# A change to a kernel

A Trainium2 kernel in raw Bass. Each change is traced through the code before it is run; then its result is given, and at the end why.

## The inputs

From the reference program:

~~~python
D_MODEL = 1024
BATCH = 1
SEQ = 512
DEPTH = 2
N_MEM = 256
GROUP_WIDTH = 512
D_MIX = 4 * GROUP_WIDTH
NORM_EPS = 1e-6
RET_HEADS = 4
RET_HEAD_DIM = 128
RET_CHUNK = 128
ROPE_BASE = 10000.0
SSD_HEADS = 8
SSD_HEAD_DIM = 64
SSD_GROUPS = 2
SSD_STATE = 128
SSD_CONV = 4
SSD_CHUNK = 128
SSD_BC = SSD_GROUPS * SSD_STATE
SSD_CONV_DIM = GROUP_WIDTH + 2 * SSD_BC
SSD_NORM_GROUP = GROUP_WIDTH // SSD_GROUPS
DT_MIN = 1e-3
DT_MAX = 1e-1
A_INIT_MIN = 1.0
A_INIT_MAX = 16.0
SB_HEADS = 4
SB_HEAD_DIM = 128
SB_BLOCK = 128
MEM_HEADS = 4
MEM_HEAD_DIM = 128
IN_SIZES = (GROUP_WIDTH, GROUP_WIDTH, GROUP_WIDTH, GROUP_WIDTH,
            SSD_CONV_DIM, GROUP_WIDTH, SSD_HEADS,
            GROUP_WIDTH, GROUP_WIDTH, GROUP_WIDTH, GROUP_WIDTH,
            GROUP_WIDTH, GROUP_WIDTH)
D_IN = sum(IN_SIZES)
D_FF = 2816
D_POOL = 256
POOL_WINDOWS = (2, 4, 8, 16)
POOL_GROUP = D_POOL // len(POOL_WINDOWS)
D_CONV = 256
CONV_WIDTH = 3
NA_HEADS = 8
NA_HEAD_DIM = 64
GRID_W = 64
def setup_inputs(seed=0):
    out = dict(first_inputs(seed))
    for name, value in second_inputs(seed + 1).items():
        if name != "x":
            out[name + "_2"] = value
    return out
def setup_inputs(seed=0):
    import zlib
    import numpy as np
    out = dict(_drawn_inputs(seed))
    spreads = {}
    factors = {'d_skip': 4.763,
     'ssd_norm_g': 3.315,
     'mem_norm_g': 8.0,
     'pool_scale_2': 2.943,
     'rpb_2': 8.0}
    for name, (base, spread) in spreads.items():
        noise = np.random.default_rng([zlib.crc32(name.encode()), seed]).standard_normal(out[name].shape)
        drawn = base * np.exp(spread * noise) if base else spread * noise
        out[name] = jnp.asarray(drawn.astype(out[name].dtype))
    for name, factor in factors.items():
        out[name] = (out[name] * factor).astype(out[name].dtype)
    return out
~~~

## The kernel

This version passes the check below. Parts that the changes do not touch are left out, as marked.

~~~python
from contextlib import ExitStack
import numpy as np
import concourse.bass as bass
from concourse import mybir
F32 = mybir.dt.float32
F32R = mybir.dt.float32r
ALU = mybir.AluOpType
ACT = mybir.ActivationFunctionType
AX = mybir.AxisListType
P = 128
DEPTH = 2
SEQ = 512
# ... lines 13 to 18 left out
HD = 128
# ... lines 20 to 22 left out
LN_EPS = 1e-5
ALPHA = (2.0 * DEPTH) ** 0.25
SCALE = HD ** -0.5
# ... lines 26 to 28 left out
BC = 512
# ... lines 30 to 39 left out
LOG_G = np.log(1.0 - 2.0 ** (-5.0 - np.arange(HEADS, dtype=np.float32))).astype(np.float32)
RET_DECAY = [float(x) for x in np.exp(np.float32(P) * LOG_G)]
PRE_G, POST_G, MEM_G, SSD_G, DT_B, A_LOG, D_SKIP = 0, 1024, 2048, 3072, 3584, 3592, 3600
ROW1 = 3608
def constants():
    f = np.float32
    i = np.arange(P)
    inv = f(10000.0) ** (-np.arange(0, HD, 2, dtype=f) / f(HD))
    ang = np.arange(SEQ, dtype=f)[:, None] * inv[None, :].astype(f)
    cos, sin = np.cos(ang).T, np.sin(ang).T
    rot = np.zeros((P, P), f)
    rot[i[64:], i[:64]] = -1.0
    rot[i[:64], i[64:]] = 1.0
    rel = (i[None, :] - i[:, None]).astype(f)
    intra = np.stack([np.where(rel >= 0, np.exp(np.maximum(rel, 0) * g), 0) * f(SCALE) for g in LOG_G], 1)
    xi = np.stack([np.broadcast_to(np.exp((i + 1).astype(f) * g), (P, P)) for g in LOG_G], 1)
# ... lines 56 to 62 stand in the diff
    }
    cl = i // NA_R
    def mask(qb, kb):
        c, k = 16 * qb + cl[:, None], 16 * kb + cl[None, :]
        lo = np.clip(c - 8, 0, GRID_W - 16)
        return np.where((k >= lo) & (k < lo + 16), 0, NEG)
    masks = np.stack([mask(0, 0), mask(2, 1), mask(1, 1), mask(1, 2), mask(3, 3)], 1)
    assert (mask(0, 1) == mask(1, 2)).all() and (mask(3, 2) == mask(2, 1)).all() and (mask(2, 2) == mask(1, 1)).all()
    sel = np.zeros((P, NA_R, P))
    for k in range(NA_R):
        sel[k - i % NA_R + 7, k, i] = 1.0
    pool = np.zeros((P, 4, 4, 144))
    t = np.arange(SEQ)
    for g, w in enumerate((2, 4, 8, 16)):
        lo, hi = np.clip(t - w // 2, 0, SEQ), np.clip(t - w // 2 + w, 0, SEQ)
        m = ((t[:, None] >= lo[None]) & (t[:, None] < hi[None])) / (hi - lo)[None].astype(f) - np.eye(SEQ)
# ... lines 79 to 86 left out
    at, out = 0, {}
# ... lines 88 to 91 left out
def build(nc, x_in, mem_in, stream, const0, const1, const2, rows1, conv1, w_dt, ln_rows, pool_w, cols2, rpb, sel_in, out):
    c0, c1, c2, _ = constants()
    _, N0 = columns(c0)
# ... lines 95 to 97 left out
    with ctx:
        def sb(name, shape, dt=F32, on=ctx):
            return on.enter_context(nc.sbuf_tensor(name, shape, dt))
        def sem(name):
            return ctx.enter_context(nc.semaphore(name))
# ... lines 103 to 114 left out
        one = ExitStack()
# ... lines 116 to 121 left out
        fA = sb("fA", [P, 4, 512], on=one)
# ... lines 123 to 131 left out
        small = sb("small", [P, 12, 32], on=one)
        with ExitStack() as over:
            sA = sb("sA", [P, 2048], on=over)
            sB = sb("sB", [P, 2048], on=over)
# ... lines 136 to 150 left out
        h_hi = sb("h_hi", [P, 12, SEQ], F32R, on=two)
        h_lo = sb("h_lo", [P, 12, SEQ], F32R, on=two)
# ... lines 153 to 162 left out
        def c1v(name):
            a, b = at1[name]
            return cst[:, a:b]
# ... lines 166 to 168 left out
        I = ident[:, 0:P]
        G = ctx.enter_context(nc.psum_tensor("G", [P, 4, 512], F32))
        A = ctx.enter_context(nc.psum_tensor("A", [P, 4, 512], F32))
# ... lines 172 to 176 left out
        g_free = [sem(f"g_free{i}") for i in range(4)]
# ... lines 178 to 187 left out
        landed = {n: sem(n) for n in "row_in conv_in wdt_in mem_in ln_in poolw_in col2_in rpb_in sel_in shift_in".split()}
        def param(eng, l, name, k=1, per=1):
            eng.wait_ge(landed[name], l * (16 * per) + 16 * k)
        for n in ("layer_begun layer_left perm_hi perm_lo row_used ln_bias ln_std ln_gain y_scaled x_added rs_in rs_out act_chain dve_chain "
                  "tr_src tr_done tr_hi tr_lo "
                  "ff_s ff_h ff_hi ff_lo half_done "
# ... lines 194 to 200 stand in the diff
            st(n)
        S = stage
        nums = [s.num for s in S.values()]
        STAGES = range(nums[0], nums[-1] + 1)
        assert nums == list(STAGES)
        def bcast(ap, shape):
# ... lines 207 to 211 left out
        def _(sp):
# ... lines 213 to 216 left out
                    sp.dma_start(raw[:, s, :, :].rearrange("p k n -> p (k n)"),
                                 stream[bass.ds(2 * m + s, 1)].rearrange("o p n -> (o p) n")).then_inc(raw_in[s], 16)
        @block.tensor
        def _(pe):
            mm = nc.tensor.matmul
# ... lines 222 to 232 stand in the diff
                        for e, emit in enumerate(emits):
                            for k in range(nk):
                                last = emit(c + k, w_hi[:, s, k, :], w_lo[:, s, k, :],
                                            b == 0 and k == 0 and e == 0, b == len(kbs) - 1 and k == nk - 1)
                        if n == 3:
                            last.then_inc(blk_used, 1)
                        elif b == len(kbs) - 1:
                            last.then_inc(g_done[bank], 1)
                        if n == len(jobs) - 1:
                            Pos.off += 1
                            c += nk
# ... lines 244 to 251 stand in the diff
                    pe.wait_ge(g_free[bank], Pos.ubase + Pos.u + 1)
            def feat(bank, hi, lo, col, n=SEQ, dst=None):
                o = G[:, bank, 0:n]
                def emit(c, wh, wl, start, stop):
                    a = wh[:, col:col + P]
                    mm(o, a, hi[:, c, 0:n], start=start, stop=False)
                    mm(o, a, lo[:, c, 0:n], start=False, stop=False)
                    return mm(o, wl[:, col:col + P], hi[:, c, 0:n], start=False, stop=stop)
                return emit
            def tok(bank, hi, lo, tile, col=0, n=BC, at=0, own_start=True):
                o = G[:, bank, at:at + n]
                def emit(c, wh, wl, start, stop):
                    a, b = hi[:, c, tile * P:tile * P + P], lo[:, c, tile * P:tile * P + P]
                    k = dict(skip_group_check=True) if n < BC else {}
                    mm(o, a, wh[:, col:col + n], start=start and own_start, stop=False, **k)
                    mm(o, a, wl[:, col:col + n], start=False, stop=False, **k)
                    return mm(o, b, wh[:, col:col + n], start=False, stop=stop, **k)
                return emit
# ... lines 270 to 282 left out
            def transposes(src, tiles, groups):
                for t in range(tiles):
                    for g in range(groups):
                        if N.tr >= 4:
                            pe.wait_ge(S["tr_lo"], N.tr - 3)
                        pe.wait_ge(S["tr_src"], N.src + t + 1)
# ... lines 289 to 319 left out
            def retention():
# ... lines 321 to 335 left out
                for c in range(TILES):
# ... lines 337 to 352 left out
                    for h in range(HEADS):
                        last = mm(A[:, 1, h * P:h * P + P], xn[:, 0, h * P:h * P + P], tA[:, c, h * P:h * P + P],
                                  start=True, stop=(c == 0))
                        if c:
                            last = mm(A[:, 1, h * P:h * P + P], sA[:, h * 512 + c * P:h * 512 + c * P + P],
# ... lines 358 to 360 left out
                finished(gate)
            SB_AT = (0, 512, 1024, 896)
            def stick():
                results_read()
                gate = gate_steps()
# ... lines 366 to 390 stand in the diff
                    if h:
                        pe.wait_ge(S["s_pvu"], h)
                    for j in range(4):
                        for i in range(j + 1):
                            last = mm(A[:, 3, j * P:j * P + P], sA[:, SB_AT[i] + (j - i) * P:SB_AT[i] + (j - i + 1) * P],
                                      tA[:, i, h * P:h * P + P], start=(i == 0), stop=(i == j))
                    last.then_inc(S["s_pv"], 1)
                finished(gate)
            def ssd():
                pe.wait_ge(S["wdt_l"], 1)
                for k in range(8):
                    o = A[0:8, 3, :]
                    mm(o, wdt_hi[:, k, :], xT_hi[:, k, :], start=(k == 0), stop=False)
                    mm(o, wdt_hi[:, k, :], xT_lo[:, k, :], start=False, stop=False)
                    last = mm(o, wdt_lo[:, k, :], xT_hi[:, k, :], start=False, stop=(k == 7))
# ... lines 406 to 408 left out
                for t in range(TILES):
                    last = nc.tensor.transpose(A[:, 2, 8 * t:8 * t + 8], xn[0:8, 1, 512 + t * P:512 + t * P + P],
                                               ident[0:8, 0:8])
                last.then_inc(S["dt_t"], 1)
                feat4()
# ... lines 414 to 420 stand in the diff
                for c in range(TILES):
                    if c >= 2:
                        pe.wait_ge(S["x_tc"], 2 * (c - 1))
                    b = c % 2
                    for i in range(4):
                        nc.tensor.transpose(A[:, b, i * P:i * P + P], fA[:, i, c * P:c * P + P], I)
                    for i in range(2):
# ... lines 428 to 431 left out
                        last = nc.tensor.transpose(A[:, 2, i * P:i * P + P], fB[:, i, c * P:c * P + P], I)
# ... lines 433 to 499 left out
            def ffn():
                for n, (units, downs) in enumerate(FF_HALVES):
                    base_pair, base_off, base_u = Pos.pair, Pos.off, Pos.u
                    assert base_off % 2 == 0
                    ub = Pos.ubase
                    with pe.Fori(0, units) as u:
# ... lines 506 to 515 stand in the diff
                for k in range(NA_R):
                    if k >= 4:
                        pe.wait_ge(S["b_gc"], k - 3)
                    mm(A[:, k % 4, 0:248], sel[0:15, k * P:k * P + P], work[0:15, 0:248],
                       start=True, stop=True).then_inc(S["b_g"], 1)
                pe.wait_ge(S["b_gc"], NA_R)
            def pool_mixer():
# ... lines 523 to 534 left out
                for ch in range(2):
                    pe.wait_ge(S["p_tc"], ch + 1)
                    mm(A[:, 2 + ch, :], poolw[:, ch, :], y2tmp(ch), start=True, stop=True).then_inc(S["p_y"], 1)
# ... lines 538 to 612 left out
        def _(act):
            fn = nc.scalar.activation
            for i in range(4):
                act.sem_inc(g_free[i], 1)
# ... lines 617 to 619 left out
            class N:
                tr, ch, rs, ff = 0, 0, 0, 0
            def link(ins):
                N.ch += 1
                ins.then_inc(S["act_chain"], 1)
                act.wait_ge(S["act_chain"], N.ch)
            def split(nk=KB):
# ... lines 627 to 629 left out
                fn(w_hi[:, s, 0:nk, :], raw[:, s, 0:nk, :], ACT.Copy).then_inc(hi_done, 1)
                Pos.off += 1
            def unit(evac, nxt):
                if nxt:
                    split(nxt[0])
                evac()
                for nk in nxt[1:]:
                    split(nk)
                Pos.u += 1
                Pos.end += len(nxt)
            def done(bank):
                if bank < 3:
# ... lines 642 to 652 stand in the diff
                Pos.u, Pos.end = Pos.u + 1, Pos.end + 1
            def tr_hi(dst, tiles, groups):
                for t in range(tiles):
                    for g in range(groups):
                        act.wait_ge(S["tr_done"], N.tr + 1)
                        fn(dst[:, 4 * g:4 * g + 4, t * P:t * P + P], A[:, N.tr % 4, :].rearrange("p (c t) -> p c t", c=4),
                           ACT.Copy).then_inc(S["tr_hi"], 1)
                        N.tr += 1
            def rsqrt(n, at=0):
# ... lines 662 to 664 left out
                link(fn(rs_t[:, at:at + n], rs_v[:, at:at + n], ACT.Ln))
                fn(rs_r[:, at:at + n], rs_t[:, at:at + n], ACT.Exp, scale=-0.5).then_inc(S["rs_out"], 1)
            def layer_norm(i):
                for a in (0, 2):
                    rsqrt(2, a)
                    act.wait_ge(S["ln_bias"], 2 * i + a // 2 + 1)
                    for t in (a, a + 1):
                        fn(x[:, t, :], x[:, t, :], ACT.Identity, scale=rs_r[:, t:t + 1],
                           bias=nmx[:, 0, t:t + 1]).then_inc(S["ln_std"], 1)
            def mem_attention():
                for q in range(TILES):
# ... lines 676 to 678 left out
                    act.wait_ge(S["m_log"], q + 1)
                    if q:
                        act.wait_ge(S["m_pt"], q)
                    for h in range(HEADS):
                        fn(sA[:, h * 256:h * 256 + 256], A[:, h // 2, (h % 2) * 256:(h % 2) * 256 + 256], ACT.Exp,
                           bias=small[:, 0, h:h + 1], scale=SCALE, accum_out=small[:, 1, h:h + 1]).then_inc(S["m_p"], 1)
# ... lines 685 to 698 stand in the diff
                    for b in range(4):
                        act.wait_ge(g_free[b], Pos.ubase + Pos.u + 2)
                        fn(buf[:, b, :], buf[:, b, :], ACT.Silu).then_inc(S["conv_silu"], 1)
                return go
            def ssd():
                unit(silu_conv(fA), (4, 4))
                act.preload_act_table_set(LN_EXP)
                param(act, Pos.l, "row_in")
                fn(small[:, 11, 0:8], row[:, A_LOG:A_LOG + 8], ACT.Exp).then_inc(S["dt_al"], 1)
                act.wait_ge(S["dt_ab"], 1)
                link(fn(small[:, 1, :], small[:, 1, :], ACT.Exp, scale=-1.0))
                fn(small[:, 1, :], small[:, 1, :], ACT.Ln, bias=1.0).then_inc(S["dt_ln"], 1)
                unit(silu_conv(fB), (4, 4))
                act.preload_act_table_set(LN_EXP)
                act.wait_ge(S["dt_sub"], 1)
                fn(small[:, 6, :], small[:, 4, :], ACT.Exp).then_inc(S["dt_ex"], 1)
                fn(small[:, 7, :], small[:, 5, :], ACT.Exp).then_inc(S["dt_ex"], 1)
                fn(small[:, 8, :], small[:, 9, :], ACT.Exp).then_inc(S["dt_ex"], 1)
                for c in range(TILES):
                    if c == 2:
                        split()
                    if c == 3:
                        gate_out()
                        act.preload_act_table_set(LN_EXP)
                    act.wait_ge(S["d_t"], c + 1)
                    fn(sB[:, 0:1024], sB[:, 0:1024], ACT.Exp).then_inc(S["d_e"], 1)
            def mixer_out(nxt):
# ... lines 726 to 731 stand in the diff
            with act.Fori(0, DEPTH) as l:
                Pos.l = l
                Pos.pair, Pos.off, Pos.end, Pos.ubase, Pos.u = l * (BLOCK1 // 2), 0, 2, l * UNITS1, 0
                N.tr, N.ch, N.rs = 0, 0, 0
                split()
                split()
# ... lines 738 to 742 left out
                unit(evac4(lambda b: mk[:, b, :], src=lambda b: G[:, b, 0:N_MEM]), K2)
                unit(evac4(lambda b: tA[:, b // 2, (b % 2) * 256:(b % 2) * 256 + 256], src=lambda b: G[:, b, 0:256]), K2)
                tr_hi(xT_hi, 4, 2)
                unit(evac4(lambda b: fA[:, b, :]), K2)
                mem_attention()
                mixer_out(K2)
                unit(evac4(lambda b: fA[:, b, :]), K2)
                unit(evac4(lambda b: fB[:, b, :]), K2)
                unit(evac4(lambda b: tA[:, b, :]), K2)
                split()
# ... lines 753 to 759 stand in the diff
                param(act, Pos.l, "wdt_in")
                fn(wdt_hi[:, :, :], wdt[:, :, :], ACT.Copy).then_inc(S["wdt_h"], 1)
                mixer_out(K2)
                ssd()
                rsqrt(8)
# ... lines 765 to 768 left out
            def ffn(nxt):
                for n, (units, downs) in enumerate(FF_HALVES):
                    base_pair, base_off, base_u, ub = Pos.pair, Pos.off, Pos.u, Pos.ubase
                    c0 = N.ff
                    with act.Fori(0, units) as u:
# ... lines 774 to 776 left out
                        for i in range(2):
                            done(i)
                            act.wait_ge(g_free[2 + i], ub + u + (base_u + 1))
                            fn(work[:, i * 512:i * 512 + 512], G[:, i, :], ACT.Silu).then_inc(g_free[i], 1)
                        for i in range(2):
                            act.wait_ge(g_free[2 + i], ub + u + (base_u + 2))
                            fn(h_hi[:, bass.ds(2 * u + i, 1), :].rearrange("p o n -> p (o n)"),
                               work[:, 1024 + i * 512:1536 + i * 512], ACT.Copy).then_inc(S["ff_hi"], 1)
# ... lines 785 to 791 left out
            with act.Fori(0, DEPTH) as l:
# ... lines 793 to 803 left out
                for k in range(NA_R):
                    act.wait_ge(S["b_g"], k + 1)
                    fn(raw_rows.rearrange("p (h k e) -> p h k e", h=8, k=8)[:, :, k, :],
                       A[:, k % 4, 0:248].rearrange("p (h e) -> p h e", h=8), ACT.Copy).then_inc(S["b_gc"], 1)
                tr_hi(xT_hi, 4, 2)
                act.wait_ge(S["tr_hi"], N.tr)
                fn(y2_hi[:, :, :].rearrange("p k (c r) -> p k c r", r=NA_R),
                   xT_hi[:, :, :].bitcast(F32).rearrange("p k (r c) -> p k c r", c=GRID_W), ACT.Copy).then_inc(S["perm_hi"], 1)
                def ub():
                    for b in range(2):
                        done(b)
                        param(act, Pos.l, "shift_in", 16, 16)
                        fn(work[:, b * 512:b * 512 + 512], G[:, b, :], ACT.Copy).then_inc(g_free[b], 1)
                    for b in range(2):
                        done(2 + b)
                        fn(work[:, 1024 + b * 512:1536 + b * 512], G[:, 2 + b, :], ACT.Copy).then_inc(g_free[2 + b], 1)
                unit(ub, K2)
                def cz():
                    for b in range(2):
                        done(b)
                        fn(work[:, 2048 + b * 512:2560 + b * 512], G[:, b, :], ACT.Copy).then_inc(g_free[b], 1)
                unit(cz, K2)
                act.wait_ge(S["b_bm"], 1)
                unit(evac4(lambda b: qp[:, b, :].rearrange("p (c r) -> p c r", r=NA_R),
                           src=lambda b: perm_view(G[:, b, :])), K2)
                unit(evac4(lambda b: kp[:, b, :].rearrange("p (c r) -> p c r", r=NA_R),
                           src=lambda b: perm_view(G[:, b, :])), K2)
                unit(evac4(lambda b: vp[:, b, :]), K2)
                for ch in range(2):
                    act.wait_ge(S["p_t"], ch + 1)
                    act.wait_ge(S["z_y"], 2)
                    fn(conv_out[:, ch * 512:ch * 512 + 512], A[:, ch, :], ACT.Copy).then_inc(S["p_tc"], 1)
                param(act, Pos.l, "col2_in")
                for ch in range(2):
                    act.wait_ge(S["p_y"], ch + 1)
                    fn(y2_hi[:, ch, :], A[:, 2 + ch, :], ACT.Copy, scale=col2[:, ch, 3:4]).then_inc(S["y2h"], 1)
                for ch in range(2):
                    fn(y2_hi[:, 2 + ch, :], work[:, 1024 + ch * 512:1536 + ch * 512], ACT.Copy).then_inc(S["y2h"], 1)
                combos = [(h, j) for h in range(NA_H) for j in range(4)]
                def exps(i):
# ... lines 844 to 847 left out
                    fn(w, w, ACT.Exp, bias=nmx[:, 0, i:i + 1], accum_out=nmx[:, 1, i:i + 1]).then_inc(S["n_p"], 1)
                def turned(i):
# ... lines 850 to 854 left out
                    fn(pt_slot(i)[:, 0:n], A[:, 2, 0:n], ACT.Copy).then_inc(S["n_tc"], 1)
                def pair_out(i):
                    act.wait_ge(S["n_o"], 8 * i + 8)
                    fn(y2_hi[:, 4 + i, :].rearrange("p (r c) -> p c r", c=GRID_W),
                       A[:, 3, :].rearrange("p (c r) -> p c r", r=NA_R), ACT.Copy).then_inc(S["n_oh"], 1)
# ... lines 860 to 875 left out
        def _(dve):
            tt, ts, stt = nc.vector.tensor_tensor, nc.vector.tensor_scalar, nc.vector.scalar_tensor_tensor
# ... lines 878 to 880 left out
            class N:
                tr, ch, rs, ff, half = 0, 0, 0, 0, 0
            def link(ins):
                N.ch += 1
                ins.then_inc(S["dve_chain"], 1)
                dve.wait_ge(S["dve_chain"], N.ch)
            def split(nk=KB):
                s = Pos.off % 2
                dve.wait_ge(hi_done, 2 * Pos.pair + Pos.off + 1)
                tt(w_lo[:, s, 0:nk, :], raw[:, s, 0:nk, :], w_hi[:, s, 0:nk, :].bitcast(F32),
                   ALU.subtract).then_inc(lo_done, 1)
                Pos.off += 1
            def unit(evac, nxt):
                if nxt:
                    split(nxt[0])
                evac()
                for nk in nxt[1:]:
                    split(nk)
                Pos.u += 1
                Pos.end += len(nxt)
# ... lines 901 to 907 left out
            def results_read():
                for bank in range(4):
                    dve.wait_ge(g_free[bank], Pos.ubase + Pos.u + 1)
            def tr_lo(dst_hi, dst_lo, tiles, groups, src=None):
                for t in range(tiles):
                    if src:
                        src(t)
                    for g in range(groups):
                        dve.wait_ge(S["tr_hi"], N.tr + 1)
                        tt(dst_lo[:, 4 * g:4 * g + 4, t * P:t * P + P], A[:, N.tr % 4, :].rearrange("p (c t) -> p c t", c=4),
                           dst_hi[:, 4 * g:4 * g + 4, t * P:t * P + P].bitcast(F32), ALU.subtract).then_inc(S["tr_lo"], 1)
                        N.tr += 1
            def rsqrt(n, scale, eps):
                ts(rs_v[:, 0:n], rs_v[:, 0:n], scale, eps, ALU.mult, ALU.add).then_inc(S["rs_in"], 1)
# ... lines 922 to 930 left out
            def rms_operand(src, tiles, g, meanwhile):
                for t in range(tiles):
                    ins = nc.vector.tensor_tensor_reduce(out=xn[:, 0, :], in0=src(t), in1=src(t), scale=1.0, scalar=0.0,
# ... lines 934 to 951 left out
            def mem_attention():
                for q in range(TILES):
# ... lines 954 to 958 left out
                    ts(small[:, 0, 0:4], small[:, 2, 0:4], -SCALE, None, ALU.mult).then_inc(S["m_nb"], 1)
                    dve.wait_ge(S["m_pt"], q + 1)
                    nc.vector.tensor_copy(sB[:, 0:1024], A[:, 2:4, :].rearrange("p b n -> p (b n)")).then_inc(S["m_ptc"], 1)
# ... lines 962 to 973 left out
            def mixer_out(first, nxt):
                tr_lo(mixT_hi, mixT_lo, TILES, 1)
                for half in range(2):
                    def add():
                        for b in range(4):
                            done(b)
                            o = y_acc[:, b, half * 512:half * 512 + 512]
                            if first:
                                ins = nc.vector.tensor_copy(o, G[:, b, :])
                            else:
                                ins = tt(o, o, G[:, b, :], ALU.add)
                            ins.then_inc(g_free[b], 1)
                            if half and not nxt:
                                dve.wait_ge(g_free[b], Pos.ubase + Pos.u + 2)
# ... lines 988 to 991 left out
            def retention():
                dve.wait_ge(const1_in, 16)
                for i in range(8):
                    f = (fA if i < 4 else fB)[:, i % 4, :]
                    dve.wait_ge(S["rot_done"], i + 1)
                    tt(xn[:, 1, 0:512], A[:, i % 4, :], c1v("sin"), ALU.mult).then_inc(S["rot_used"], 1)
# ... lines 998 to 1006 left out
                for c in range(3):
                    dve.wait_ge(S["rz_t"], c + 1)
                    ins = tt(sB[:, c * 512:c * 512 + 512].rearrange("p (h n) -> p h n", h=4),
                             A[:, c, :].rearrange("p (h n) -> p h n", h=4), heads(c1v("zeta")), ALU.mult)
                    ins.then_inc(S["rz_used"], 1)
                for c in range(TILES):
# ... lines 1013 to 1015 left out
                    tt(xn[:, 0, 0:512], A[:, 0, :], c1v("intra"), ALU.mult).then_inc(S["r_sm"], 1)
                    dve.wait_ge(S["r_y"], c + 1)
                    nc.vector.tensor_copy(mix[:, c, :], A[:, 1, :]).then_inc(S["r_yu"], 1)
                    if c < 3:
                        dve.wait_ge(S["r_kv"], c + 1)
                        for h in range(HEADS):
# ... lines 1022 to 1024 left out
                            else:
                                stt(out=o, in0=o, scalar=RET_DECAY[h], in1=k, op0=ALU.mult,
                                    op1=ALU.add).then_inc(S["r_st"], 1)
# ... lines 1028 to 1030 left out
                for i in range(16):
                    ins = nc.vector.bn_stats(stats[:, i, :], m3[:, i, :])
                link(ins)
                for i in range(16):
                    ins = nc.vector.bn_aggr(mean_var[:, i, :], stats[:, i, :])
                link(ins)
                link(nc.vector.tensor_copy(rs_v[:, 0:16], mean_var[:, :, 1]))
                rsqrt(16, 1.0, EPS)
                link(tt(m3, m3, heads(mean_var[:, :, 0], 16), ALU.subtract))
                link(tt(m3, m3, heads(rs_r[:, 0:16], 16), ALU.mult))
                gated()
# ... lines 1042 to 1068 stand in the diff
                dve.wait_ge(S["s_pvu"], 4)
                gated()
            def conv_in(buf, base):
                def go():
                    param(dve, Pos.l, "conv_in")
                    for b in range(4):
                        done(b)
                        f, w = buf[:, b, :], conv[:, base + b, :]
                        link(ts(f, G[:, b, :], w[:, 3:4], w[:, 4:5], ALU.mult, ALU.add))
                        for s in (1, 2, 3):
                            ins = stt(out=f[:, s:], in0=G[:, b, 0:512 - s], scalar=w[:, 3 - s:4 - s], in1=f[:, s:],
                                      op0=ALU.mult, op1=ALU.add)
                            if s < 3:
                                link(ins)
                        ins.then_inc(g_free[b], 1)
# ... lines 1084 to 1086 left out
            def ssd():
                dve.wait_ge(S["dt_p"], 1)
                nc.vector.tensor_copy(xn[0:8, 1, 512:1024], A[0:8, 3, :]).then_inc(S["dt_row"], 1)
                unit(conv_in(fA, 0), (4, 4))
                dve.wait_ge(S["dt_t"], 1)
                u, ab = small[:, 0, :], small[:, 1, :]
                link(tt(u.rearrange("p (t h) -> p t h", h=8), A[:, 2, 0:32].rearrange("p (t h) -> p t h", h=8),
                        row[:, DT_B:DT_B + 8].unsqueeze(1).to_broadcast([P, 4, 8]), ALU.add))
                stt(out=ab, in0=u, scalar=-1.0, in1=u, op0=ALU.mult, op1=ALU.max).then_inc(S["dt_ab"], 1)
                dve.wait_ge(S["dt_ln"], 1)
                dl = small[:, 2, :]
                link(stt(out=dl, in0=u, scalar=0.0, in1=ab, op0=ALU.max, op1=ALU.add))
                dve.wait_ge(S["dt_al"], 1)
                stt(out=small[:, 3, :].rearrange("p (t h) -> p t h", h=8), in0=dl.rearrange("p (t h) -> p t h", h=8),
                    scalar=-1.0, in1=small[:, 11, 0:8].unsqueeze(1).to_broadcast([P, 4, 8]),
                    op0=ALU.mult, op1=ALU.mult).then_inc(S["dt_da"], 1)
# ... lines 1103 to 1109 stand in the diff
                    nc.vector.tensor_copy(tA[:, c, :], A[:, c % 2, :]).then_inc(S["x_tc"], 1)
                    nc.vector.tensor_copy(xn[:, c // 2, (c % 2) * 256:(c % 2) * 256 + 256],
                                          A[:, 2, 0:256]).then_inc(S["x_tc"], 1)
                dve.wait_ge(S["x_tc"], 8)
                def weighted(c):
                    f2 = fA[:, c, :].rearrange("p (h n) -> p h n", n=64)
                    link(tt(f2, tA[:, c, :].rearrange("p (h n) -> p h n", n=64), per_head(dl[:, 8 * c:8 * c + 8]), ALU.mult))
                    if c < 3:
                        link(tt(sA[:, c * 512:c * 512 + 512].rearrange("p (h n) -> p h n", n=64), f2,
                                per_head(small[:, 8, 8 * c:8 * c + 8]), ALU.mult))
                def gated_squares(c):
                    m = mix[:, c, :]
                    link(tt(m, m, tB[:, c, :], ALU.mult))
                    for g in range(2):
                        v = m[:, g * 256:g * 256 + 256]
                        link(nc.vector.tensor_tensor_reduce(out=sB[:, 512 + g * 256:768 + g * 256], in0=v, in1=v, scale=1.0,
# ... lines 1126 to 1129 left out
                for c in range(TILES):
# ... lines 1131 to 1136 left out
                    tt(t, t, c1v("upto_neg").unsqueeze(1).to_broadcast([P, 8, P]), ALU.min).then_inc(S["d_t"], 1)
# ... lines 1138 to 1140 left out
                    for g in range(2):
                        ins = tt(sB[:, 1024 + g * 512:1536 + g * 512].rearrange("p (h n) -> p h n", n=P),
                                 sB[:, g * 512:g * 512 + 512].rearrange("p (h n) -> p h n", n=P),
                                 A[:, 2, g * P:g * P + P].unsqueeze(1).to_broadcast([P, 4, P]), ALU.mult)
                    ins.then_inc(S["d_sc"], 1)
# ... lines 1146 to 1148 left out
                    if c:
                        dve.wait_ge(S["d_sc"], c + 1)
                        tt(part.rearrange("p (h n) -> p h n", n=64), A[:, 0, :].rearrange("p (h n) -> p h n", n=64),
                           per_head(small[:, 6, 8 * c:8 * c + 8]), ALU.mult).then_inc(S["d_in"], 1)
# ... lines 1153 to 1156 left out
                    elif c < 3:
                        s3 = state[:, :].rearrange("p (h n) -> p h n", n=64)
                        link(tt(s3, s3, per_head(small[:, 7, 8 * c:8 * c + 8]), ALU.mult))
                        tt(state[:, :], state[:, :], A[:, 1, :], ALU.add).then_inc(S["d_st"], 1)
# ... lines 1161 to 1174 left out
                for c in range(TILES):
                    for g in range(2):
                        o = mix[:, c, g * 256:g * 256 + 256]
                        ins = stt(out=o, in0=o, scalar=rs_r[:, 2 * c + g:2 * c + g + 1],
                                  in1=row[:, SSD_G + g * 256:SSD_G + g * 256 + 256], op0=ALU.mult, op1=ALU.mult)
                    ins.then_inc(S["tr_src"], 1)
# ... lines 1181 to 1188 left out
            K2 = (4, 4)
            with dve.Fori(0, DEPTH) as l:
# ... lines 1191 to 1215 left out
                tt(wdt_lo[:, :, :], wdt[:, :, :], wdt_hi[:, :, :].bitcast(F32), ALU.subtract).then_inc(S["wdt_l"], 1)
# ... lines 1217 to 1224 left out
                for t in (2, 3):
                    dve.wait_ge(S["y_scaled"], t + 1)
                    tt(x[:, t, :], x[:, t, :], y_acc[:, t, :], ALU.add).then_inc(S["x_added"], 1)
# ... lines 1228 to 1230 left out
            def add_half(scale, half, eps=None):
                def go():
                    for b in range(4):
                        done(b)
                        o = x[:, b, half * 512:half * 512 + 512]
                        if scale == 1.0:
                            ins = tt(o, o, G[:, b, :], ALU.add)
                        else:
                            ins = stt(out=o, in0=o, scalar=scale, in1=G[:, b, :], op0=ALU.mult, op1=ALU.add)
                        ins.then_inc(g_free[b], 1)
                        if eps is None:
                            continue
                        dve.wait_ge(g_free[b], Pos.ubase + Pos.u + 2)
                        ins = nc.vector.bn_stats(stats[:, 2 * b + half, :], o)
                        if half and b % 2:
                            link(ins)
                            for t in (b - 1, b):
                                ins = nc.vector.bn_aggr(mean_var[:, t, :],
                                                        stats[:, 2 * t:2 * t + 2, :].rearrange("p a b -> p (a b)"))
                            link(ins)
                            ts(rs_v[:, b - 1:b + 1], mean_var[:, b - 1:b + 1, 1], eps, None, ALU.add).then_inc(S["rs_in"], 1)
                return go
            def ffn(nxt):
                for n, (units, downs) in enumerate(FF_HALVES):
                    base_pair, base_off, base_u, ub = Pos.pair, Pos.off, Pos.u, Pos.ubase
                    c0 = N.ff
                    with dve.Fori(0, units) as u:
# ... lines 1258 to 1260 left out
                        for i in range(2):
                            done(2 + i)
                            dve.wait_ge(g_free[i], ub + u + base_u + 2)
                            ins = tt(work[:, 1024 + i * 512:1536 + i * 512], work[:, i * 512:i * 512 + 512],
                                     G[:, 2 + i, :], ALU.mult)
                            ins.then_inc(g_free[2 + i], 1)
                        for i in range(2):
                            dve.wait_ge(S["ff_hi"], 2 * u + (c0 + i + 1))
                            a = bass.ds(2 * u + i, 1)
                            tt(h_lo[:, a, :].rearrange("p o n -> p (o n)"), work[:, 1024 + i * 512:1536 + i * 512],
                               h_hi[:, a, :].rearrange("p o n -> p (o n)").bitcast(F32), ALU.subtract).then_inc(S["ff_lo"], 1)
# ... lines 1272 to 1276 left out
                    scale, eps = (2.0 * ALPHA, None) if n == 0 else (1.0, 4.0 * LN_EPS)
# ... lines 1278 to 1291 left out
            with dve.Fori(0, DEPTH) as l:
# ... lines 1293 to 1310 left out
                for h in range(NA_H):
                    for m, off in enumerate((16, 0, 16, 32, 16)):
                        ins = tt(bm[:, h, m, :].rearrange("p (c r) -> p c r", c=16),
                                 shifted[:, h, :, off:off + 16].rearrange("p k e -> p e k"), masks[:, m], ALU.add)
                ins.then_inc(S["b_bm"], 1)
                unit(none, K2)
                def conv_z():
                    for b in range(2):
                        done(2 + b)
                        dve.wait_ge(g_free[b], Pos.ubase + Pos.u + 2)
                        z = work[:, 2048 + b * 512:2560 + b * 512]
                        tt(z, z, G[:, 2 + b, :], ALU.mult).then_inc(g_free[2 + b], 1)
# ... lines 1323 to 1335 left out
                for ch in range(2):
                    dve.wait_ge(S["y2h"], ch + 1)
                    stt(out=y2_lo[:, ch, :], in0=A[:, 2 + ch, :], scalar=col2[:, ch, 3:4], in1=y2_hi[:, ch, :].bitcast(F32),
                        op0=ALU.mult, op1=ALU.subtract).then_inc(S["y2l"], 1)
                for ch in range(2):
                    dve.wait_ge(S["y2h"], ch + 3)
                    tt(y2_lo[:, 2 + ch, :], work[:, 1024 + ch * 512:1536 + ch * 512], y2_hi[:, 2 + ch, :].bitcast(F32),
                       ALU.subtract).then_inc(S["y2l"], 1)
                combos = [(h, j) for h in range(NA_H) for j in range(4)]
                def biased(i):
# ... lines 1346 to 1360 left out
                    ts(nmx[:, 0, i:i + 1], nmx[:, 2, i:i + 1], -1.0, None, ALU.mult).then_inc(S["n_m"], 1)
                def normed(i):
# ... lines 1363 to 1367 left out
                    ts(w, w, nmx[:, 3, i:i + 1], None, ALU.mult).then_inc(S["n_pn"], 1)
                def pair_out(i):
                    dve.wait_ge(S["n_oh"], i + 1)
                    tt(y2_lo[:, 4 + i, :].rearrange("p (r c) -> p c r", c=GRID_W), A[:, 3, :].rearrange("p (c r) -> p c r", r=NA_R),
                       y2_hi[:, 4 + i, :].bitcast(F32).rearrange("p (r c) -> p c r", c=GRID_W),
                       ALU.subtract).then_inc(S["n_ol"], 1)
# ... lines 1374 to 1389 left out
        def _(pool):
            def load_mem():
                pool.dma_start(mem_t,
                               mem_in.rearrange("a (t p) d -> p (a t) d", p=P)).then_inc(landed["mem_in"], 16)
            load_mem()
            with pool.Fori(0, DEPTH) as l:
                pool.wait_ge(layer_open, l + 1)
                pool.sem_inc(S["layer_begun"], 1)
                pool.dma_start(row[:, :], rows1[bass.ds(l, 1)].to_broadcast([P, ROW1])).then_inc(landed["row_in"], 16)
                pool.dma_start(conv[:, :, :].rearrange("p a b -> p (a b)"),
                               conv1[bass.ds(l, 1)].rearrange("o p n -> (o p) n")).then_inc(landed["conv_in"], 16)
                pool.dma_start(wdt[:, :, :].rearrange("p a b -> p (a b)"),
                               w_dt[bass.ds(l, 1)].rearrange("o p n -> (o p) n")).then_inc(landed["wdt_in"], 16)
# ... lines 1403 to 1413 left out
                for t in range(2):
                    pool.wait_ge(S["y_scaled"], t + 1)
                    nc.gpsimd.tensor_tensor(x[:, t, :], x[:, t, :], y_acc[:, t, :], ALU.add).then_inc(S["x_added"], 1)
# ... lines 1417 to 1421 left out
            with pool.Fori(0, DEPTH) as l:
                pool.wait_ge(layer_open, l + 1 + DEPTH)
                pool.sem_inc(S["layer_begun"], 1)
                def load_ln(i):
                    pool.dma_start(lnr[:, :, :].rearrange("p a b -> p (a b)"),
                                   ln_rows[bass.ds(l, 1), i, :].to_broadcast([P, 2 * D])).then_inc(landed["ln_in"], 16)
                def add_bias(i):
                    param(pool, l, "ln_in", i + 1, 3)
                    for t in range(TILES):
                        pool.wait_ge(S["ln_gain"], 4 * i + t + 1)
                        nc.gpsimd.tensor_tensor(x[:, t, :], x[:, t, :], lnr[:, 1, :], ALU.add).then_inc(S["tr_src"], 1)
                    pool.wait_ge(S["tr_src"], 4 * (i + 2))
                load_ln(0)
                pool.dma_start(poolw[:, :, :].rearrange("p a b -> p (a b)"),
                               pool_w[bass.ds(l, 1)].rearrange("o p n -> (o p) n")).then_inc(landed["poolw_in"], 16)
                pool.dma_start(col2[:, :, :].rearrange("p a b -> p (a b)"),
                               cols2[bass.ds(l, 1)].rearrange("o p n -> (o p) n")).then_inc(landed["col2_in"], 16)
                pool.wait_ge(S["half_done"], 1)
                pool.dma_start(work[0:15, 0:248], rpb[bass.ds(l, 1)].rearrange("o p n -> (o p) n")).then_inc(landed["rpb_in"], 16)
                pool.dma_start(sel[0:15, :], sel_in).then_inc(landed["sel_in"], 16)
# ... lines 1442 to 1445 left out
                for c in range(16):
                    pool.dma_start(shifted[8 * c:8 * c + 8, :, :, c + 1:c + 32],
                                   raw_rows[8 * c:8 * c + 8, :].rearrange("p (h k e) -> p h k e", h=8, k=8)
                                   ).then_inc(landed["shift_in"], 16)
# ... lines 1450 to 1460 left out
def weight_stream(v):
    out = []
    def add(w, col, rows=None):
# ... lines 1464 to 1497 left out
        for half in range(2):
# ... lines 1499 to 1530 left out
~~~

## The check

Each version is built for the chip and then run in the instruction-level simulator with its race detector on. The run must end, and the outputs must be finite and agree with the reference within bounds. A version can fail by a data race, a semaphore race, a deadlock, NaN or inf, wrong values, a read of memory that it has not written, or a refusal by the build. The simulator fills memory that was never written with NaN and refuses most reads of bytes that still belong to an earlier tile.

## Change 1, to the kernel above

~~~diff
--- before.py
+++ after.py
@@ -56,7 +56,7 @@
     zeta = np.stack([np.exp((P - 1 - i).astype(f) * g) * f(SCALE) for g in LOG_G], 1)
     first = {
         "cos": np.concatenate([cos, cos]), "sin": np.concatenate([sin, sin]), "rot": rot,
-        "upto": (i[:, None] <= i[None, :]), "from": (i[:, None] >= i[None, :]), "ones": np.ones((P, P)),
+        "upto": (i[:, None] <= i[None, :]), "minus_from": -1.0 * (i[:, None] >= i[None, :]), "minus_ones": -np.ones((P, P)),
         "upto_neg": np.where(i[:, None] <= i[None, :], 0, NEG), "before": (i[:, None] < i[None, :]),
         "before_neg": np.where(i[:, None] < i[None, :], 0, NEG),
         "intra": intra.reshape(P, -1), "xi": xi.reshape(P, -1), "zeta": zeta,
@@ -194,7 +194,7 @@
                   "ev_mem ev_a ev_b ev_c ev_d "
                   "m_log m_nb m_p m_pt m_ptc m_o m_y "
                   "rot_done rot_used ret_ready rz_t rz_used r_s r_sm r_y r_kv r_yu r_st mix_ready "
-                  "s_log s_ab s_ln s_sp s_cum s_d s_w s_pv s_pvu "
+                  "s_log s_ln s_sp s_cum s_w s_pv s_pvu "
                   "conv_done conv_silu x_t x_tc dt_p dt_ab dt_ln dt_da dt_cs dt_sub dt_ex dt_al wdt_h wdt_l "
                   "dt_row dt_t d_skip d_in d_kv d_bc d_t d_e d_sc d_y d_yu d_st "
                   "b_g b_gc b_bm b_raw p_t p_tc p_y z_y y2h y2l n_s n_m n_p n_pn n_t n_tc n_o n_oh n_ol").split():
@@ -222,11 +222,13 @@
             pe.sem_inc(blk_used, 2)
             class Pos:
                 pair, off, ubase, u = 0, 0, 0, 0
-            def gemm_steps(kbs, jobs):
+            def gemm_steps(kbs, jobs, operand_ready=None):
                 c = 0
                 for b, nk in enumerate(kbs):
                     s = Pos.off % 2
                     pe.wait_ge(lo_done, 2 * Pos.pair + Pos.off + 3)
+                    if operand_ready:
+                        operand_ready(c + nk)
                     for n, (bank, emits) in enumerate(jobs):
                         if b == 0:
                             pe.wait_ge(g_free[bank], Pos.ubase + Pos.u + 1)
@@ -244,8 +246,8 @@
                             if b == len(kbs) - 1:
                                 Pos.u += 1
                         yield
-            def gemm(kbs, jobs):
-                for _ in gemm_steps(kbs, jobs):
+            def gemm(kbs, jobs, operand_ready=None):
+                for _ in gemm_steps(kbs, jobs, operand_ready):
                     pass
             def results_read():
                 for bank in range(4):
@@ -366,25 +368,21 @@
                 flat = A[:, :, :].rearrange("p b n -> p (b n)")
                 for h in range(HEADS):
                     if h:
-                        pe.wait_ge(S["s_d"], h)
+                        pe.wait_ge(S["s_w"], h)
                     for i in range(4):
                         n = (4 - i) * P
                         last = mm(flat[:, SB_AT[i]:SB_AT[i] + n], fB[:, h, i * P:i * P + P], fA[:, h, i * P:SEQ],
-                                  start=True, stop=True, skip_group_check=True)
+                                  start=(i != 3), stop=True, skip_group_check=True)
                     last.then_inc(S["s_log"], 1)
                     advance(gate, (2, 2, 1, 0)[h])
                     pe.wait_ge(S["s_sp"], h + 1)
                     for i in range(4):
                         for k in range(i, 4):
                             w, n = (k - i) * P, (4 - k) * P
-                            last = mm(flat[:, SB_AT[i] + w:SB_AT[i] + w + n], c1v("from" if k == i else "ones"),
-                                      sB[:, SB_AT[k]:SB_AT[k] + n], start=(k == i and i != 3), stop=(k == 3),
-                                      skip_group_check=True)
-                        if i == 1:
-                            last = mm(flat[:, SB_AT[3]:SB_AT[3] + P], c1v("from"), sB[:, SB_AT[3]:SB_AT[3] + P],
-                                      start=False, stop=True, skip_group_check=True)
-                        if i == 2:
-                            break
+                            mm(flat[:, SB_AT[i] + w:SB_AT[i] + w + n], c1v("minus_from" if k == i else "minus_ones"),
+                               sB[:, SB_AT[k]:SB_AT[k] + n], start=False, stop=False, skip_group_check=True)
+                        last = mm(flat[:, SB_AT[i]:SB_AT[i] + P], I, c1v("before_neg"), start=False, stop=True,
+                                  skip_group_check=True)
                     last.then_inc(S["s_cum"], 1)
                     advance(gate, (1, 1, 1, 0)[h])
                     pe.wait_ge(S["s_w"], h + 1)
@@ -414,7 +412,7 @@
                 pe.wait_ge(S["dt_da"], 1)
                 da = small[:, 3, :]
                 mm(A[:, 2, 0:32], c1v("upto"), da, start=True, stop=True)
-                mm(A[:, 2, 32:64], c1v("ones"), da, start=True, stop=True).then_inc(S["dt_cs"], 1)
+                mm(A[:, 2, 32:64], c1v("minus_ones"), da, start=True, stop=True).then_inc(S["dt_cs"], 1)
                 gate = gate_steps()
                 advance(gate, 5)
                 pe.wait_ge(S["conv_silu"], 8)
@@ -506,10 +504,10 @@
                         Pos.pair, Pos.off, Pos.ubase, Pos.u = base_pair + u, base_off, ub + u, base_u
                         feat4()
                     Pos.pair, Pos.off, Pos.ubase, Pos.u = base_pair, base_off + 2 * units, ub, base_u + units
+                    for half in range(2):
+                        gemm(downs, [(o, [tok(o, h_hi, h_lo, o)]) for o in range(4)],
+                             lambda chunks: pe.wait_ge(S["ff_lo"], N.ff + chunks))
                     N.ff += 2 * units
-                    pe.wait_ge(S["ff_lo"], N.ff)
-                    for half in range(2):
-                        gemm(downs, [(o, [tok(o, h_hi, h_lo, o)]) for o in range(4)])
             def bias():
                 param(pe, Pos.l, "rpb_in")
                 param(pe, Pos.l, "sel_in")
@@ -642,11 +640,11 @@
                     act.wait_ge(g_done[bank], Pos.ubase + Pos.u + 1)
                 else:
                     act.wait_ge(blk_used, 2 * Pos.pair + Pos.end + 2)
-            def evac4(dst, func=ACT.Copy, src=None):
+            def evac4(dst, func=ACT.Copy, src=None, scale=1.0):
                 def go():
                     for b in range(4):
                         done(b)
-                        fn(dst(b), src(b) if src else G[:, b, :], func).then_inc(g_free[b], 1)
+                        fn(dst(b), src(b) if src else G[:, b, :], func, scale=scale).then_inc(g_free[b], 1)
                 return go
             def gate_out():
                 evac4(lambda b: tB[:, b, :], ACT.Silu)()
@@ -685,14 +683,16 @@
                 gate_out()
             def stick():
                 act.preload_act_table_set(LN_EXP)
+                flat = A[:, :, :].rearrange("p b n -> p (b n)")[:, 0:1280]
                 for h in range(HEADS):
                     if h == 3:
                         split()
-                    act.wait_ge(S["s_ab"], h + 1)
+                    act.wait_ge(S["s_log"], h + 1)
+                    link(fn(sB[:, 0:1280], flat, ACT.Abs))
                     link(fn(sB[:, 0:1280], sB[:, 0:1280], ACT.Exp, scale=-1.0))
                     fn(sB[:, 0:1280], sB[:, 0:1280], ACT.Ln, bias=1.0).then_inc(S["s_ln"], 1)
-                    act.wait_ge(S["s_d"], h + 1)
-                    fn(sA[:, 0:1280], sA[:, 0:1280], ACT.Exp).then_inc(S["s_w"], 1)
+                    act.wait_ge(S["s_cum"], h + 1)
+                    fn(sA[:, 0:1280], flat, ACT.Exp).then_inc(S["s_w"], 1)
                 gate_out()
             def silu_conv(buf):
                 def go():
@@ -726,6 +726,7 @@
                 tr_hi(mixT_hi, TILES, 1)
                 unit(lambda: None, (4,))
                 unit(lambda: None, nxt)
+            act.wait_ge(landed["mem_in"], 16)
             act.dma_start(x[:, :, :], x_in.rearrange("a (t p) d -> p (a t) d", p=P)).then_inc(x_loaded, 16)
             act.dma_start(cst[:, :], const1).then_inc(const1_in, 16)
             T, K2 = (4, 4), (4, 4)
@@ -753,7 +754,7 @@
                 rsqrt(16)
                 gate_out()
                 mixer_out(K2)
-                unit(evac4(lambda b: fA[:, b, :]), K2)
+                unit(evac4(lambda b: fA[:, b, :], scale=SCALE), K2)
                 unit(evac4(lambda b: fB[:, b, :]), K2)
                 unit(evac4(lambda b: tA[:, b, :]), K2)
                 stick()
@@ -1042,27 +1043,16 @@
             SB_AT = (0, 512, 1024, 896)
             def stick():
                 flat = A[:, :, :].rearrange("p b n -> p (b n)")[:, 0:1280]
-                L, E = sA[:, 0:1280], sB[:, 0:1280]
+                E = sB[:, 0:1280]
                 for h in range(HEADS):
                     if h == 3:
                         gate_split()
-                    dve.wait_ge(S["s_log"], h + 1)
-                    if h:
-                        dve.wait_ge(S["s_pv"], h)
-                    link(ts(L, flat, SCALE, None, ALU.mult))
-                    stt(out=E, in0=L, scalar=-1.0, in1=L, op0=ALU.mult, op1=ALU.max).then_inc(S["s_ab"], 1)
                     dve.wait_ge(S["s_ln"], h + 1)
-                    link(stt(out=E, in0=L, scalar=0.0, in1=E, op0=ALU.max, op1=ALU.add))
+                    link(stt(out=E, in0=flat, scalar=0.0, in1=E, op0=ALU.max, op1=ALU.add))
                     for i in range(4):
                         e = sB[:, SB_AT[i]:SB_AT[i] + P]
                         ins = tt(e, e, c1v("before"), ALU.mult)
                     ins.then_inc(S["s_sp"], 1)
-                    dve.wait_ge(S["s_cum"], h + 1)
-                    link(tt(L, L, flat, ALU.subtract))
-                    for i in range(4):
-                        e = sA[:, SB_AT[i]:SB_AT[i] + P]
-                        ins = tt(e, e, c1v("before_neg"), ALU.min)
-                    ins.then_inc(S["s_d"], 1)
                     dve.wait_ge(S["s_pv"], h + 1)
                     nc.vector.tensor_copy(mix[:, :, h * P:h * P + P],
                                           A[:, 3, :].rearrange("p (j n) -> p j n", j=4)).then_inc(S["s_pvu"], 1)
@@ -1103,7 +1093,7 @@
                 unit(conv_in(fB, 4), (4, 4))
                 dve.wait_ge(S["dt_cs"], 1)
                 nc.vector.tensor_copy(small[:, 4, :], A[:, 2, 0:32])
-                link(nc.vector.tensor_copy(small[:, 5, :], A[:, 2, 32:64]))
+                link(ts(small[:, 5, :], A[:, 2, 32:64], -1.0, None, ALU.mult))
                 tt(small[:, 9, :], small[:, 5, :], small[:, 4, :], ALU.subtract).then_inc(S["dt_sub"], 1)
                 for c in range(TILES):
                     dve.wait_ge(S["x_t"], c + 1)
~~~

### Trace

1. Hunks in order.
   - Constants: `from` and `ones` become `minus_from` and `minus_ones`, same shapes and position.
   - Semaphores: `s_ab` and `s_d` are dropped.
   - `gemm_steps`/`gemm`: an optional `operand_ready(c + nk)` is called per block.
   - PE `stick`: A banks 0 to 2. Logits use `start=(i != 3)`, negated sums accumulate onto them, and an identity matmul adds the mask.
   - PE `ssd`: `minus_ones` goes into A[:, 2, 32:64].
   - PE `ffn`: the `ff_lo` wait moves into the blocks.
   - ACT: `evac4` gains `scale`. `stick` reads PSUM directly with Abs and Exp. There is a new `mem_in` wait before the x load, and fA is evacuated with SCALE.
   - DVE: `stick` is shortened, and small[:, 5] is multiplied by -1.

2. Constants. Each replacement is P by P in the same dict slot, so column offsets hold. The printed uses of the old names are all replaced. Whether an omitted line still names `from` or `ones` is not shown. `-1.0 * bool` and `-np.ones` are ordinary floats. In `ssd`, the matmul gives minus the sum and `ts(small[:, 5, :], ..., -1.0, None, ALU.mult)` restores it. That is a single PSUM input on the Vector engine, which is legal. small[:, 9] is then total minus cumulative, as before.

3. Written bits for the logits. SB_AT is (0, 512, 1024, 896), with widths 512, 384, 256, 128.
   - i=0 covers flat 0 to 511 (bank 0), start True.
   - i=1 covers 512 to 895 (bank 1), start True.
   - i=2 covers 1024 to 1279 (bank 2), start True.
   - i=3 covers 896 to 1023 (bank 1), start False.
   
   Does i=3 add onto stale data? The Trainium skill's PSUM page says a first matmul clears the bits of its whole 2 KiB bank and a later one without the flag overwrites where the bit is clear. The i=1 matmul cleared columns 384 to 511 of bank 1, so i=3 overwrites and sets them. A start there would have cleared block 1's bits, and the sums would then have overwritten its logits. With `start=(i != 3)`, all 1280 columns hold logits with bits set.

4. The sums, by hand.
   - i=0: k=0 adds at 0 to 511 from sB 0 to 511; k=1 at 128 to 511 from sB 512 to 895; k=2 at 256 to 511 from sB 1024 to 1279; k=3 at 384 to 511 from sB 896 to 1023.
   - i=1: k=1 at 512 to 895, k=2 at 640 to 895, k=3 at 768 to 895.
   - i=2: k=2 at 1024 to 1279, k=3 at 1152 to 1279.
   - i=3: k=3 at 896 to 1023.
   
   All are start False, giving logit minus the reversed cumulative sum. Then `I` times `before_neg` adds 0 or NEG to the first 128 columns of each block, which are the diagonal blocks. The old code took `min` with the same table. NEG's value is left out, but it is also added as a mask in `bm`. A large finite negative gives Exp zero in both forms. Could columns whose last write had stop False be refused on read? The old code left 0 to 127 written only by k=0 with `stop=(k == 3)` False, and the DVE read it, so the builder and simulator accept that under `skip_group_check`.

5. Scaling. fA is evacuated as `Copy` with SCALE, and the logits are bilinear in fA and fB. The printed logits are the only use of that fA before the next evacuation, so `flat` equals the old L. Softplus is max(flat, 0) plus Ln(1 + Exp(-|flat|)). Abs sits in every table set by the Trainium skill's ScalarE page, so LN_EXP being loaded does not hurt it.

6. Ordering inside a head, h=0. PE `s_log`=1. ACT waits 1, Abs goes to sB, a link follows, then Exp, a link, and Ln gives `s_ln`=1. DVE waits 1, `stt` reads flat and E, links, the four `tt` run, and `s_sp`=1. PE waits 1 and writes banks 0 to 2. Both readers are finished: Abs before `s_ln`, `stt` before `s_sp`. `s_cum`=1 releases ACT Exp flat into sA, `s_w`=1 releases the pv matmuls into bank 3, and `s_pv`=1 releases the DVE copy.

7. Across heads, h=1. Which wait protects the logits from ACT's Exp of h=0? `pe.wait_ge(S["s_w"], h)` does. sB is overwritten by Abs once `s_log`=2; ACT has passed `s_cum`=1, so the PE reads of sB are over. sA was guarded by the removed DVE wait on `s_pv`. Now ACT Exp waits `s_cum`=2, whose increment sits on a PE matmul issued after pv of h=0, and matmuls complete in program order. Bank 3 is guarded by `s_pvu`. h=3 repeats this, with counts ending at 4. Bank collision: ACT reads flat only up to 1279, in banks 0 to 2, while the DVE copy is on bank 3. The DVE `stt` and the ACT reads are separated by `s_ln` and by `s_sp` then `s_cum`.

8. Entry at h=0. Abs now writes sB where the DVE once did, but after the same `s_log`. The PE issues that after retention's sB reads, and after the retention and mixer results produced by DVE. The first sA write is later than before, behind `s_cum`.

9. Deadlock around the splits. The gate advances 3, 3, 2 steps in heads 0 to 2, eight in all. ACT's `split()` at h=3 follows `s_w`=3, by which point the PE can issue all its steps without head 3. DVE's `gate_split` follows `s_pvu`=3 and needs only that ACT split. There is no cycle.

10. `ffn`. In half 0 of a layer's first `ffn`, N.ff is 0. A first block of 4 chunks waits `ff_lo` >= 4, and chunk 2u+i is written at increment c0+2u+i+1, so chunks 0 to 3 are present. DVE waits `ff_hi` before each, so h_hi is covered as well. Blocks continue with c+nk up to the contraction's chunk count, which equals 2*units. The lambda runs before `N.ff += 2 * units`, so half 1 starts from the right base. The lo_done wait now precedes the `ff_lo` wait, but neither producer needs the PE to pass either. The last block still waits for the whole count, so no later guard is lost.

11. `act.wait_ge(landed["mem_in"], 16)`. Pool's first instruction is `load_mem()`, with no wait before it. 16 is the full count of that DMA, so it arrives without ACT. Any reload belongs to a later layer. No cycle or ambiguous wait shows.

12. Semaphores. Dropping two names keeps the stage numbers contiguous, and no printed line uses `s_ab` or `s_d`. The extra ACT link raises its own counter N.ch in step.

13. Weighing. No fault follows from the printed lines. The riskiest new access is the accumulation onto logits in bank 1, closed by `start=(i != 3)`. Next is the sA rewrite without the old `s_pv` wait, closed by `act.wait_ge(S["s_cum"], h + 1)`. Small doubt remains over omitted uses of the renamed constants and over NEG. The forecast is a pass.

Verdict before the run: it passes the check (chance of passing: 87 in 100).

### Result

The version passed the check.

## Why change 1 passed

A near version was refused by the build:

~~~text
AssertionError: scalar_tensor_tensor: in0 and in1 cannot both be in PSUM; an instruction reads at most one non-scalar input from PSUM (copy one to SBUF first)
  line 1519, in kernel: build(nc, *args, out)
  line 875, in build: @block.vector
  line 1205, in _: stick()
  line 1050, in stick: stt(out=E, in0=flat, scalar=-1.0, in1=flat, op0=ALU.mult, op1=ALU.max).then_inc(S["s_ab"], 1)
~~~

From that version to this one:

~~~diff
--- before.py
+++ after.py
@@ -195,5 +195,5 @@
                   "m_log m_nb m_p m_pt m_ptc m_o m_y "
                   "rot_done rot_used ret_ready rz_t rz_used r_s r_sm r_y r_kv r_yu r_st mix_ready "
-                  "s_log s_ab s_ln s_sp s_cum s_d s_w s_pv s_pvu "
+                  "s_log s_ln s_sp s_cum s_w s_pv s_pvu "
                   "conv_done conv_silu x_t x_tc dt_p dt_ab dt_ln dt_da dt_cs dt_sub dt_ex dt_al wdt_h wdt_l "
                   "dt_row dt_t d_skip d_in d_kv d_bc d_t d_e d_sc d_y d_yu d_st "
@@ -373,5 +373,5 @@
                         n = (4 - i) * P
                         last = mm(flat[:, SB_AT[i]:SB_AT[i] + n], fB[:, h, i * P:i * P + P], fA[:, h, i * P:SEQ],
-                                  start=True, stop=True, skip_group_check=True)
+                                  start=(i != 3), stop=True, skip_group_check=True)
                     last.then_inc(S["s_log"], 1)
                     advance(gate, (2, 2, 1, 0)[h])
@@ -688,5 +688,6 @@
                     if h == 3:
                         split()
-                    act.wait_ge(S["s_ab"], h + 1)
+                    act.wait_ge(S["s_log"], h + 1)
+                    link(fn(sB[:, 0:1280], flat, ACT.Abs))
                     link(fn(sB[:, 0:1280], sB[:, 0:1280], ACT.Exp, scale=-1.0))
                     fn(sB[:, 0:1280], sB[:, 0:1280], ACT.Ln, bias=1.0).then_inc(S["s_ln"], 1)
@@ -1047,6 +1048,4 @@
                     if h == 3:
                         gate_split()
-                    dve.wait_ge(S["s_log"], h + 1)
-                    stt(out=E, in0=flat, scalar=-1.0, in1=flat, op0=ALU.mult, op1=ALU.max).then_inc(S["s_ab"], 1)
                     dve.wait_ge(S["s_ln"], h + 1)
                     link(stt(out=E, in0=flat, scalar=0.0, in1=E, op0=ALU.max, op1=ALU.add))
~~~

The easiest place to break is the softplus, now fed straight from PSUM. The near version computed |logit| with `stt(out=E, in0=flat, scalar=-1.0, in1=flat, ...)`, where `flat` is a view of A in PSUM. The message names the rule: at most one non-scalar input from PSUM. The PSUM skill page agrees for VectorE and says the chip reads the second one as zeros without an error.

Here `fn(sB[:, 0:1280], flat, ACT.Abs)` takes one PSUM input, after `act.wait_ge(S["s_log"], h + 1)`. The remaining `stt(out=E, in0=flat, scalar=0.0, in1=E, ...)` pairs `flat` with sB in SBUF. The kernel before the change first scaled `flat` into sA, so both its inputs were in SBUF.

The same edit made the i=3 logits `start=(i != 3)`. The skill page says `first_mm` clears the written bits of the whole 2 KiB bank. With `start=True` there, the i=1 logits at flat columns 512 to 895 would lose their bits, and the sums, all `start=False`, would overwrite them. The build refused the near version first, so that effect was not run. The passing run agrees with the accumulation as written.

The trace in hindsight. The forecast was right. Step 3 decided the numeric part: i=3 at 896 to 1023 shares bank 1 with i=1 at 512 to 895 and overwrites on cleared bits. Steps 6 and 7 close the ordering. The trace applied the one-PSUM-input rule only to the `ts` of step 2. It never tested the `stt` that reads `flat` and E, which is legal, and that is the rule the near version broke. Step 9 rests on the left-out body of `gate_split`, step 10 on the left-out `FF_HALVES` and `downs`, and step 8 partly on left-out retention lines. The pass settles for the simulator the doubts over NEG and over other uses of the renamed constants.

To carry over. When a change drops an SBUF copy and reads PSUM directly, count the PSUM tensor inputs of each VectorE instruction. When later matmuls now add onto earlier results, check every start flag in the shared bank.
